# A change to a kernel

A Trainium2 kernel in raw Bass. Each change is traced through the code before it is run; then its result is given, and at the end why.

## The inputs

From the reference program:

~~~python
D_MODEL = 1024
BATCH = 1
SEQ = 512
DEPTH = 2
A_HEAD_DIM = 64
A_WIDTH = D_MODEL // 2
A_HEADS = A_WIDTH // A_HEAD_DIM
MOBA_BLOCK = 256
MOBA_TOPK = 3
MOBA_Q_CHUNK = 32
B_WIDTH = D_MODEL // 2
B_HEADS = 4
B_HEAD_DIM = B_WIDTH // B_HEADS
B_QKV_BLOCK = 4
B_CONV = 4
MLSTM_CHUNK = 64
C_WIDTH = D_MODEL
C_GROUPS = 8
C_CHUNK = 128
IN_WIDTH = 4 * A_WIDTH + 2 * B_WIDTH
MIX_WIDTH = A_WIDTH + B_WIDTH
N_EVEN = (DEPTH + 1) // 2
N_ODD = DEPTH // 2
NEG = -1e30
kernel_name = "hybrid_moba_mlstm_gmlp_block"
_drawn_inputs = setup_inputs
def setup_inputs(seed: int = 0) -> dict:
    key = jax.random.key(seed)
    ks = jax.random.split(key, 24)
    def nrm(k, shape, sc):
        return jax.random.normal(k, shape, jnp.float32) * sc
    nblk = B_WIDTH // B_QKV_BLOCK
    i_bias = nrm(ks[15], (N_EVEN, B_HEADS), 0.1)
    f_bias = jnp.linspace(3.0, 6.0, B_HEADS, dtype=jnp.float32)[None, :] + nrm(ks[16], (N_EVEN, B_HEADS), 0.1)
    return {
        "x": nrm(ks[0], (BATCH, SEQ, D_MODEL), 1.0),
        "c": nrm(ks[1], (BATCH, D_MODEL), 1.0),
        "ln_g": 1.0 + nrm(ks[2], (DEPTH, D_MODEL), 0.1),
        "ada_w": nrm(ks[3], (DEPTH, D_MODEL, 3 * D_MODEL), 0.5 * D_MODEL ** -0.5),
        "ada_b": nrm(ks[4], (DEPTH, 3 * D_MODEL), 0.02),
        "w_in": nrm(ks[5], (DEPTH, D_MODEL, IN_WIDTH), D_MODEL ** -0.5),
        "w_out": nrm(ks[6], (DEPTH, MIX_WIDTH, D_MODEL), MIX_WIDTH ** -0.5),
        "a_q_g": 1.0 + nrm(ks[7], (N_EVEN, A_HEAD_DIM), 0.1),
        "a_k_g": 1.0 + nrm(ks[8], (N_EVEN, A_HEAD_DIM), 0.1),
        "b_conv_w": nrm(ks[9], (N_EVEN, B_CONV, B_WIDTH), B_CONV ** -0.5),
        "b_conv_b": nrm(ks[10], (N_EVEN, B_WIDTH), 0.02),
        "b_wq": nrm(ks[11], (N_EVEN, nblk, B_QKV_BLOCK, B_QKV_BLOCK), B_QKV_BLOCK ** -0.5),
        "b_wk": nrm(ks[12], (N_EVEN, nblk, B_QKV_BLOCK, B_QKV_BLOCK), B_QKV_BLOCK ** -0.5),
        "b_wv": nrm(ks[13], (N_EVEN, nblk, B_QKV_BLOCK, B_QKV_BLOCK), B_QKV_BLOCK ** -0.5),
        "b_w_gates": nrm(ks[14], (N_EVEN, 3 * B_WIDTH, 2 * B_HEADS), (3 * B_WIDTH) ** -0.5),
        "b_b_gates": jnp.concatenate([i_bias, f_bias], axis=-1),
        "b_out_g": 1.0 + nrm(ks[17], (N_EVEN, B_WIDTH), 0.1),
        "b_skip": 1.0 + nrm(ks[18], (N_EVEN, B_WIDTH), 0.1),
        "c_ln_g": 1.0 + nrm(ks[19], (N_ODD, C_WIDTH), 0.1),
        "c_ln_b": nrm(ks[20], (N_ODD, C_WIDTH), 0.02),
        "c_ws": nrm(ks[21], (N_ODD, C_GROUPS, C_CHUNK, C_CHUNK), C_CHUNK ** -0.5),
        "c_bs": 1.0 + nrm(ks[22], (N_ODD, C_GROUPS, C_CHUNK), 0.1),
    }
def setup_inputs(seed=0):
    import zlib
    import numpy as np
    out = dict(_drawn_inputs(seed))
    spreads = {}
    factors = {'a_q_g': 8.0,
     'a_k_g': 8.0,
     'b_conv_b': 8.0,
     'b_out_g': 3.857,
     'b_skip': 6.013,
     'c_ln_g': 5.084,
     'c_ln_b': 39.653,
     'c_bs': 3.663}
    for name, (base, spread) in spreads.items():
        noise = np.random.default_rng([zlib.crc32(name.encode()), seed]).standard_normal(out[name].shape)
        drawn = base * np.exp(spread * noise) if base else spread * noise
        out[name] = jnp.asarray(drawn.astype(out[name].dtype))
    for name, factor in factors.items():
        out[name] = (out[name] * factor).astype(out[name].dtype)
    return out
~~~

## The kernel

This version passes the check below. Parts that the changes do not touch are left out, as marked.

~~~python
from contextlib import ExitStack
import concourse.bass as bass
from concourse import mybir
F32 = mybir.dt.float32
F32R = mybir.dt.float32r
BF16 = mybir.dt.bfloat16
ALU = mybir.AluOpType
ACT = mybir.ActivationFunctionType
AX_X = mybir.AxisListType.X
P = 128
D = 1024
T = 512
KT = D // P
NT = T // P
# ... lines 15 to 17 left out
DA = 64
MH = 4
# ... lines 20 to 22 left out
SPLIT = 2
# ... lines 24 to 38 stand in the diff
ADA_LATER = [(0, 4), (0, 5), (1, 2), (1, 3), (1, 0), (1, 1), (1, 4), (1, 5)]
ADA = ADA_FIRST + ADA_LATER
# ... lines 41 to 47 stand in the diff
    for w in range(1, NHALF):
        stream.append(("w", w))
        for n, after in ADA_LANDS.items():
# ... lines 51 to 60 left out
UNITS = [(2 * p + e, i, e) for p in range(AH // 2) for i in range(NT) for e in range(2)]
NU = len(UNITS)
S_ORDER = (0, 1, 3, 2)
PAD = 256
def PT_ON_ACT(u):
    return UNITS[u][1] == 3
# ... lines 67 to 78 stand in the diff
        def sb(name, shape, dt=F32):
            return ctx.enter_context(nc.sbuf_tensor(name, shape, dt))
        def sem(name):
            return ctx.enter_context(nc.semaphore(name))
        acc = [ctx.enter_context(nc.psum_tensor(f"acc{g}", [P, 512], F32)) for g in range(4)]
        work = [ctx.enter_context(nc.psum_tensor(f"work{g}", [P, 512], F32)) for g in range(4)]
# ... lines 85 to 90 left out
        xres = sb("xres", [P, NT, D])
        mid = sb("mid", [P, 4160])
        xc = sb("xc", [P, MH, T])
        conv = sb("conv", [P, MH, T])
        vals = sb("vals", [P, NT * MH * VP])
        num = sb("num", [P, NT * MH, VP])
        wts = sb("wts", [P, 1280])
        probs = sb("probs", [P, 3, T])
# ... lines 99 to 116 left out
        gt = sb("gt", [P, 12, 16])
# ... lines 118 to 120 left out
        qs = sb("qs", [P, 5, 64])
# ... lines 122 to 124 left out
        bx = mid[:, 0:4 * 515].rearrange("p (h t) -> p h t", h=4)
        k_raw = mid[:, 0:2048].rearrange("p (t n) -> p t n", t=NT)
        q_raw = mid[:, 2064:2064 + 2048].rearrange("p (t n) -> p t n", t=NT)
# ... lines 128 to 134 left out
        avals = vals[:, 0:2048].rearrange("p (t n) -> p t n", t=NT)
        wvt = wts[:, 0:512].rearrange("p (h c) -> p h c", h=4)
        ws_raw = num[:, 0:8, 0:P]
        lnb_bc = vals[:, 0:1024]
        bs_bc = gate_bc[:, :].rearrange("p (g t) -> p g t", g=8)
# ... lines 140 to 146 stand in the diff
        wqkv = wts[:, 640:688].rearrange("p (m h o) -> p m h o", m=3, h=4)
        wg_pad = num[:, :, :].rearrange("p a b -> p (a b)")[:, 1040:1424].rearrange("p (b r) -> p b r", r=32)
        tmp = conv
# ... lines 150 to 157 left out
        acc_freed_act, acc_freed_dve = sem("acc_freed_act"), sem("acc_freed_dve")
        rows_in, x_in, small_in, ws_in, wg_in = (sem("rows_in"), [sem(f"x_in{t}") for t in range(NT)],
                                                 sem("small_in"), sem("ws_in"), sem("wg_in"))
        consts, pool_step, dve_step, act_step = sem("consts"), sem("pool_step"), sem("dve_step"), sem("act_step")
        wg_zero, pool_prep = sem("wg_zero"), sem("pool_prep")
        rows_in_pool = sem("rows_in_pool")
        rows_t, cols_ready = sem("rows_t"), sem("cols_ready")
# ... lines 165 to 169 left out
        ada_evac, modc_psum, mod_ready = sem("ada_evac"), sem("modc_psum"), sem("mod_ready")
        gate_b_in, gate_psum, gate_ready = sem("gate_b_in"), sem("gate_psum"), sem("gate_ready")
        h_exact, h_hi, h_ready = sem("h_exact"), sem("h_hi"), sem("h_ready")
        conv_step, xc_ready = sem("conv_step"), sem("xc_ready")
# ... lines 174 to 186 left out
        q_evac, k_evac, qk_ss, qk_ln, k_norm = (sem("q_evac"), sem("k_evac"), sem("qk_ss"),
                                                        sem("qk_ln"), sem("k_norm"))
        sq_used = sem("sq_used")
        qt_zero, qt_psum, kt_psum, qt_ready, kt_ready = (sem("qt_zero"), sem("qt_psum"), sem("kt_psum"),
                                                         sem("qt_ready"), sem("kt_ready"))
        s_psum, bias_ready, exp_ready, p_ready, pt_psum, pt_dve, pt_act, o_psum = (
# ... lines 193 to 198 stand in the diff
        ss1_ready, var1_ready, ln1_ready, xn1_ready = (sem("ss1_ready"), sem("var1_ready"), sem("ln1_ready"),
# ... lines 200 to 209 left out
        x_view = x[0].rearrange("(t p) d -> p t d", p=P)
# ... lines 211 to 215 left out
        def half_done(eng, w):
            if w % 2:
# ... lines 218 to 224 stand in the diff
                eng.wait_ge(acc_freed_dve, 4 * before + g + 1)
            else:
                eng.wait_ge(acc_freed_act, 4 * (chunk - before) + g + 1)
# ... lines 228 to 231 left out
        def _(sp):
            for t in range(NT):
                sp.dma_start(xres[:, t, :], x_view[:, t, :]).then_inc(x_in[t], 16)
            for n, (kind, m) in enumerate(STREAM):
                if n >= RAW:
                    before = STREAM[n - RAW]
                    if before[0] == "ada":
                        sp.wait_ge(ada_used, before[1] + 1)
                    else:
                        sp.wait_ge(w_lo_ready, PARTS * (before[1] + 1))
                if kind == "ada":
                    layer, cc = ADA[m // 2]
                    src = ada_views[layer][:, KH * (m % 2):KH * (m % 2) + KH, CH * cc:CH * cc + CH]
                else:
# ... lines 246 to 255 stand in the diff
                    sp.wait_ge(out_ready, 4 * cc + t + 1)
                    sp.dma_start(out_view[:, t, CH * cc:CH * cc + CH],
                                 xres[:, t, CH * cc:CH * cc + CH]).then_inc(stored, 16)
            sp.wait_ge(stored, 16 * 8)
        @block.gpsimd
        def _(pool):
            count = [0]
            def link(ins):
                count[0] += 1
                ins.then_inc(pool_step, 1)
                pool.wait_ge(pool_step, count[0])
# ... lines 267 to 315 left out
            last.then_inc(pool_prep, 1)
            link(pool.memset(head_sel[:], 0.0))
            pool.affine_select(out=head_sel[:], in_=head_sel[:], compare_op=ALU.not_equal, fill=1.0, base=0,
                               pattern=[[-1, MH], [0, P]], channel_multiplier=1).then_inc(pool_prep, 1)
# ... lines 320 to 322 left out
                                        base=-32 * g, pattern=[[-1, 8]], channel_multiplier=1))
# ... lines 324 to 329 stand in the diff
                row = ada_row[:, n % 2, :]
# ... lines 331 to 338 left out
                for kh in range(2):
# ... lines 340 to 342 left out
                    if kh:
                        link(pool.tensor_tensor(row, row, raw[:, s, 0, :], ALU.add))
                        pool.tensor_tensor(row, row, raw[:, s, 1, :], ALU.add).then_inc(ada_used, 1)
                    else:
                        pool.tensor_tensor(row, raw[:, s, 0, :], raw[:, s, 1, :], ALU.add).then_inc(ada_used, 1)
                        pool.wait_ge(ada_used, 2 * n + 1)
# ... lines 349 to 356 stand in the diff
            for h in range(MH):
                for n, s in enumerate(S_ORDER):
                    pool.wait_ge(wt_mult, NT * h + n + 1)
                    blk = wts[:, OFF[s]:OFF[s] + P]
                    pool.affine_select(out=blk, in_=blk, compare_op=ALU.is_ge, fill=0.0, base=0,
                                       pattern=[[1, P]], channel_multiplier=-1).then_inc(wt_ready, 1)
            pool.wait_ge(st_psum, 4 * MH)
            pool.wait_ge(wt_ready, NT * MH)
            for e in range(2):
                if e:
                    pool.wait_ge(qt_zero, 1)
                pool.memset(xres[64 - 64 * e:P - 64 * e, :, CH * e:CH * e + CH], 0.0).then_inc(qt_zero, 1)
# ... lines 369 to 375 stand in the diff
        def _(pe):
            def group(w, g):
                chunk, kh = HALVES[w]
                layout, name = CHUNKS[chunk][4:6]
# ... lines 380 to 409 left out
            def ada_pair(n, bank):
                for kh in range(2):
                    s = landed(pe, ("ada", 2 * n + kh))
                    for j in range(4):
                        last = pe.matmul(bank[32 * j:32 * j + 32, :], c_pad[:, KH * kh + j, :], raw[:, s, j, :],
                                         start=kh == 0, stop=kh == 1, tile_position=(0, 32 * j))
                        if j == 3 and kh == 0:
                            last.then_inc(ada_used, 1)
                last.then_inc(ada_used, 1)
# ... lines 419 to 432 left out
            for t in range(NT):
                pe.wait_ge(xn_ready, t + 1)
                for hf in range(2):
# ... lines 436 to 438 left out
                    for q in range(4):
                        k = 4 * hf + q
                        last = pe.transpose(acc[n % 4][:, P * q:P * q + P], xres[:, t, P * k:P * k + P], ident[:, :])
                    last.then_inc(xt_psum, 1)
            pe.wait_ge(rows_in, 16 * 2)
            pe.wait_ge(rows_in_pool, 16 * 9)
# ... lines 445 to 454 stand in the diff
                for hf in range(2):
# ... lines 456 to 511 left out
            def cumulate():
# ... lines 513 to 516 left out
            def a_rows():
# ... lines 518 to 521 left out
            def m_cols():
# ... lines 523 to 541 left out
            def m_values_out(h):
                pe.wait_ge(wt_ready, NT * (h + 1))
                for t in range(NT):
                    bank = work[1 + t // 2]
                    at = 256 * (t % 2)
                    for s in range(t + 1):
                        o = OFF[s] + P * (t - s)
                        last = pe.matmul(bank[:, at:at + P + 1], wts[:, o:o + P], mvals[:, s, h, 0:P + 1],
                                         start=s == 0, stop=s == t)
                    if t % 2:
                        last.then_inc(pv_psum, 1)
# ... lines 553 to 559 stand in the diff
                    last = pe.transpose(work[3][:, P * t:P * t + P], num[:, 4 * t + h, 0:P], ident[:, :])
                last.then_inc(hbt_psum, 1)
            def qk_transposes(n):
                if n == 0:
                    pe.wait_ge(q_evac, 4)
                    pe.wait_ge(num_evac, 2 * MH)
                if n == 4:
                    pe.wait_ge(k_norm, 4)
                if 2 <= n < 6:
                    pe.wait_ge(qt_ready, n - 1)
                if n >= 6:
                    pe.wait_ge(kt_ready, n - 5)
                src = q_raw if n < 4 else k_raw
                p = n % 4
                for t in range(NT):
                    last = pe.transpose(work[n % 2][:, P * t:P * t + P], src[:, t, P * p:P * p + P], ident[:, :])
                last.then_inc(qt_psum if n < 4 else kt_psum, 1)
# ... lines 577 to 589 left out
            def p_transposes(u):
# ... lines 591 to 594 left out
                for j in range(i + 1):
                    last = pe.transpose(work[2][:, P * j:P * j + P], probs[:, u % 3, P * j:P * j + P], ident[:, :])
                last.then_inc(pt_psum, 1)
            def a_values(p):
# ... lines 599 to 608 stand in the diff
                        last = pe.matmul(work[3][64 * e:64 * e + 64, P * j:T], avals[:, j, DA * h:DA * h + DA],
# ... lines 610 to 641 left out
            def at(slot, job):
                extra.setdefault(slot, []).append(job)
            for t in range(NT):
                at((2, t), lambda t=t: m_values(t))
            for n in range(8):
# ... lines 647 to 663 stand in the diff
            for t, slot in enumerate(((15, 2), (15, 3), (16, 0), (16, 1))):
                at(slot, lambda t=t: h1_transposes(t))
# ... lines 666 to 672 stand in the diff
            for n in range(4, 12):
                at(ADA_USE_SLOT[n], lambda n=n: ada_use(n))
# ... lines 675 to 682 left out
        def _(act_e):
            count = [0]
            def link(ins):
                count[0] += 1
                ins.then_inc(act_step, 1)
                act_e.wait_ge(act_step, count[0])
            def copy(dst, src):
                return nc.scalar.activation(dst, src, ACT.Copy)
            def rsqrt(y, v, ready, n, done):
                act_e.wait_ge(ready, n)
                link(nc.scalar.activation(y, v, ACT.Ln))
                nc.scalar.activation(y, y, ACT.Exp, scale=-0.5).then_inc(done, 1)
# ... lines 695 to 737 left out
            def at(slot, job):
                todo.setdefault(slot, []).append(job)
            def acc_wait(w, g):
                act_e.wait_ge(acc_ready, 4 * (w // 2) + g + 1)
# ... lines 742 to 746 left out
            def bx_out(g):
                acc_wait(1, g)
                copy(bx[:, g, 3:3 + T], acc[g][:, :]).then_inc(acc_freed_act, 1)
            def gate_act(w, g, k):
                acc_wait(w, g)
                nc.scalar.activation(act[:, k, :], acc[g][:, :], ACT.Silu).then_inc(acc_freed_act, 1)
            def mv_out(t):
                act_e.wait_ge(mv_psum, t + 1)
                if t == 0:
# ... lines 756 to 762 stand in the diff
                copy((mq if n < 4 else mk)[:, n % 4, :], work[n % 3][:, :]).then_inc(mqk_evac, 1)
            def gates_out():
                act_e.wait_ge(g_psum, 1)
                copy(gates_t[:, :], work[0][:, :]).then_inc(g_evac, 1)
            def gates_log():
                nc.scalar.preload_act_table_set(LNEXP)
                act_e.wait_ge(gt_abs, 1)
                link(nc.scalar.activation(gt[:, 3, :], gt[:, 2, :], ACT.Exp, scale=-1.0))
                nc.scalar.activation(gt[:, 3, :], gt[:, 3, :], ACT.Ln, bias=1.0).then_inc(gt_ln, 1)
            def guard():
# ... lines 773 to 780 left out
            def num_out(h):
                for a in range(2):
                    act_e.wait_ge(pv_psum, 2 * h + a + 1)
                    dst = num[:, :, :].rearrange("p (t h) v -> p t h v", t=NT)[:, 2 * a:2 * a + 2, h, 0:P + 1]
                    src = work[1 + a][:, :].rearrange("p (t v) -> p t v", t=2)[:, :, 0:P + 1]
                    copy(dst, src).then_inc(num_evac, 1)
            def qk_out(w, g, dst, evac):
                n = g + (4 if dst is k_raw else 0)
                acc_wait(w, g)
                copy(dst[:, g, :], acc[g][:, :]).then_inc(evac, 1)
                if n >= 2:
# ... lines 792 to 799 stand in the diff
                    r = slice(64 * e, 64 * e + 64)
                    last = nc.scalar.activation(qt[r, 2 * p + e, :], work[p % 2][r, :], ACT.Copy,
                                                scale=col("q_g", 0)[r])
                last.then_inc(qt_ready, 1)
            def attention(u):
                if u < NU:
                    h, i, e = UNITS[u]
                    n = P * (i + 1)
                    act_e.wait_ge(bias_ready, u + 1)
# ... lines 809 to 811 left out
                    nc.scalar.activation(probs[:, u % 3, 0:n], work[u % 2][:, 0:n], ACT.Exp, bias=mx[:, 1, u:u + 1],
                                         scale=qs[:, 4, q:q + 1], accum_out=rs[:, 0, u:u + 1]).then_inc(exp_ready, 1)
                v = u - LAG
                if 0 <= v < NU and PT_ON_ACT(v):
                    h, i, e = UNITS[v]
                    act_e.wait_ge(pt_psum, v + 1)
                    copy(probs_t[:, e, 0:i + 1, P * i:P * i + P],
                         work[2][:, 0:P * (i + 1)].rearrange("p (j q) -> p j q", j=i + 1)).then_inc(pt_act, 1)
                if u in YA_SPLIT:
                    y_hi_part(4 + YA_SPLIT[u])
# ... lines 822 to 828 stand in the diff
                nc.scalar.activation(probs[:, :, :].rearrange("p a b -> p (a b)")[:, 0:D], xres[:, t, :], ACT.Square,
                                     accum_out=rms[:, 0, 4 + t:5 + t]).then_inc(ss1_ready, 1)
                rsqrt(rms[:, 2, 4 + t:5 + t], rms[:, 1, 4 + t:5 + t], var1_ready, t + 1, ln1_ready)
            def h1_hi_part(t):
                act_e.wait_ge(h1_exact, KT * (t + 1))
                copy(act_hi[:, :, P * t:P * t + P], act[:, :, P * t:P * t + P]).then_inc(h1_hi, 1)
            def gelu_v(w, g):
                cc = (w - 17) // 2
                acc_wait(w, g)
# ... lines 838 to 847 left out
            def silu_z(w, g):
# ... lines 849 to 852 left out
                nc.scalar.activation(tmp[:, n % 4, :], acc[g][:, :], ACT.Silu).then_inc(acc_freed_act, 1)
            def z1_hi_part(k):
                half_done(act_e, 27)
                act_e.wait_ge(z1_exact, k + 1)
                copy(act_hi[:, k, :], act[:, k, :]).then_inc(z1_hi, 1)
# ... lines 858 to 860 left out
            at((0, 1), wm_out)
# ... lines 862 to 872 stand in the diff
                at((23, g), lambda g=g: gelu_u(23, g))
                at((25, g), lambda g=g: silu_z(25, g))
# ... lines 875 to 900 stand in the diff
# ... lines 901 to 920 left out
        def _(dve):
            v_e = nc.vector
            count = [0]
            def link(ins):
                count[0] += 1
                ins.then_inc(dve_step, 1)
                dve.wait_ge(dve_step, count[0])
# ... lines 928 to 940 left out
            def mod_out(n):
                layer, cc = ADA[n]
# ... lines 943 to 951 left out
            def gate_out(n):
                cc = ADA[n][1]
# ... lines 954 to 986 left out
            def at(slot, job):
                todo.setdefault(slot, []).append(job)
# ... lines 989 to 991 left out
            def sg_out():
                dve.wait_ge(small_in, 16 * 6)
                for a in range(2):
                    dve.wait_ge(sg_psum0, 4 * a + 4)
                    v_e.tensor_tensor(sg_add[:, 4 * a:4 * a + 4, :], work[a][:, :].rearrange("p (g t) -> p g t", g=4),
                                      bs_bc[:, 4 * a:4 * a + 4, :], ALU.add).then_inc(sg_ready, 1)
# ... lines 998 to 1001 left out
            def conv_tap(j, h):
                w = col("conv_w", 4 * j + h)
                if j == 0:
                    dve.wait_ge(acc_freed_act, h + 1)
# ... lines 1006 to 1012 stand in the diff
            def skip_part():
                dve.wait_ge(mqk_psum, 8)
                for h in range(MH):
# ... lines 1016 to 1027 left out
            def log_forget():
# ... lines 1029 to 1035 left out
            def a_cols():
# ... lines 1037 to 1039 left out
            def running_max():
# ... lines 1041 to 1049 left out
            def m_exponent():
                dve.wait_ge(mc_psum, 1)
                v_e.tensor_tensor(gt[:, 7, :], work[1][:, 0:16], gt[:, 5, :], ALU.subtract).then_inc(mc_ready, 1)
            def weights(h, part):
                if part == 0 and h:
                    dve.wait_ge(pv_psum, 2 * h)
                for n, s in enumerate(S_ORDER):
# ... lines 1057 to 1062 left out
                    v_e.scalar_tensor_tensor(out=wts[:, OFF[s]:OFF[s] + m], in0=work[bank][:, at_:at_ + m],
                                             scalar=float(P) ** -0.5, in1=expw[:, OFF[s]:OFF[s] + m], op0=ALU.mult,
                                             op1=ALU.mult).then_inc(wt_mult, 1)
            def head_stats(h):
# ... lines 1067 to 1071 left out
                    ins = v_e.bn_aggr(mv2[:, 4 * t + h, :], st6[:, 4 * t + h, :])
# ... lines 1073 to 1084 stand in the diff
                link(v_e.tensor_tensor(gt[:, 8, :], gt[:, 8, :], gt[:, 9, :], ALU.max))
                link(v_e.reciprocal(gt[:, 10, :], gt[:, 8, :]))
# ... lines 1087 to 1092 stand in the diff
                for t in range(NT):
                    v = k_raw[:, t, :].rearrange("p (h d) -> p h d", h=AH)
                    v_e.tensor_tensor(v, v, qs[:, 2, 32 + 8 * t:40 + 8 * t].unsqueeze(2).to_broadcast((P, AH, DA)),
                                      ALU.mult).then_inc(k_norm, 1)
            def hb_part():
                dve.wait_ge(mln_ready, 1)
# ... lines 1099 to 1104 left out
            def kt_out(p):
                dve.wait_ge(kt_psum, p + 1)
                v_e.tensor_scalar(kt[:, p, :], work[p % 2][:, :], col("k_g", 0), None, ALU.mult).then_inc(kt_ready, 1)
            def yb_out(h):
                dve.wait_ge(hbt_psum, h + 1)
                if h == 0:
                    dve.wait_ge(skip_done, 1)
# ... lines 1112 to 1118 stand in the diff
                    h, i, e = UNITS[u]
                    n = P * (i + 1)
                    q = 8 * i + h
                    dve.wait_ge(s_psum, u + 1)
                    link(v_e.reduce_max(mx[:, 0, u:u + 1], work[u % 2][:, 0:n], AX_X))
                    v_e.scalar_tensor_tensor(out=mx[:, 1, u:u + 1], in0=mx[:, 0, u:u + 1], scalar=-1.0,
                                             in1=qs[:, 4, q:q + 1], op0=ALU.mult, op1=ALU.mult).then_inc(bias_ready, 1)
# ... lines 1126 to 1140 left out
                if u in YA_SPLIT:
# ... lines 1142 to 1148 stand in the diff
                minus(act_lo[:, k, :], act[:, k, :], act_hi[:, k, :]).then_inc(y_ready, 1)
            def residual(w, g, done):
                cc = CHUNKS[HALVES[w][0]][2]
                dve.wait_ge(acc_ready, 4 * (w // 2) + g + 1)
                v_e.tensor_tensor(tmp[:, g, :], acc[g][:, :], gate_bc[:, CH * cc:CH * cc + CH],
                                  ALU.mult).then_inc(acc_freed_dve, 1)
                dve.wait_ge(acc_freed_dve, 4 * sum(n < HALVES[w][0] for n in DVE_CHUNKS) + g + 1)
# ... lines 1156 to 1171 left out
            def h1_part(t):
                dve.wait_ge(h1_psum, t + 1)
                dve.wait_ge(mod_ready, 8)
                for k in range(KT):
                    v_e.tensor_scalar(act[:, k, P * t:P * t + P], work[k // 4][:, P * (k % 4):P * (k % 4) + P],
                                      gain[:, 1, k:k + 1], mod[:, 1, k:k + 1], ALU.mult, ALU.add).then_inc(h1_exact, 1)
            def h1_lo_part(t):
                dve.wait_ge(h1_hi, t + 1)
                cs = slice(P * t, P * t + P)
# ... lines 1181 to 1187 stand in the diff
                    ins = v_e.bn_aggr(mv2[:, g, :], st6[:, 2 * g:2 * g + 2, :].rearrange("p a b -> p (a b)"))
                    link(ins)
            def cv_norm():
                v_e.tensor_scalar(rms[:, 1, 0:4], mv2[:, 0:4, 1], 1e-5, None, ALU.add).then_inc(cvar_ready, 1)
                dve.wait_ge(cln_ready, 1)
                refine(rms[:, 2, 0:4], rms[:, 1, 0:4], rms[:, 3, 0:4])
                for t in range(NT):
                    v_e.tensor_scalar(vg[:, t, :], vg[:, t, :], mv2[:, t, 0:1], rms[:, 2, t:t + 1], ALU.subtract,
                                      ALU.mult).then_inc(vn_ready, 1)
            def spatial_out(g):
                dve.wait_ge(sg_psum, g + 1)
                t3 = probs[:, g % 3, :].rearrange("p (t q) -> p t q", t=NT)
                link(v_e.scalar_tensor_tensor(out=t3, in0=work[g % 3][:, :].rearrange("p (t q) -> p t q", t=NT),
# ... lines 1201 to 1210 stand in the diff
                dve.wait_ge(z1_hi, k + 1)
                minus(act_lo[:, k, :], act[:, k, :], act_hi[:, k, :]).then_inc(z1_ready, 1)
            at((0, 2), sg_out)
# ... lines 1214 to 1223 stand in the diff
                at((22, g), lambda g=g: spatial_out(g))
                at((24, g), lambda g=g: spatial_out(4 + g))
                at((25, g), lambda g=g: z_out(g))
# ... lines 1227 to 1256 stand in the diff
            at((15, 2), lambda: h1_part(0))
# ... lines 1258 to 1296 left out
~~~

## The check

Each version is built for the chip and then run in the instruction-level simulator with its race detector on. The run must end, and the outputs must be finite and agree with the reference within bounds. A version can fail by a data race, a semaphore race, a deadlock, NaN or inf, wrong values, a read of memory that it has not written, or a refusal by the build. The simulator fills memory that was never written with NaN and refuses most reads of bytes that still belong to an earlier tile.

## Change 1, to the kernel above

~~~diff
--- before.py
+++ after.py
@@ -24,15 +24,16 @@
 PARTS = 2
 LNEXP = "natural_log_exp_and_others"
 CHUNKS = [
-    ("in", 0, 4, (0, 1), "feature", "bx"), ("in", 0, 3, (0, 1), "feature", "az"),
-    ("in", 0, 5, (0, 1), "feature", "bz"), ("in", 0, 0, (0, 1), "token", "aq"),
-    ("in", 0, 1, (0, 1), "token", "ak"), ("in", 0, 2, (0, 1), "token", "av"),
+    ("in", 0, 4, (0, 1), "feature", "bx"), ("in", 0, 5, (0, 1), "feature", "bz"),
+    ("in", 0, 0, (0, 1), "token", "aq"), ("in", 0, 1, (0, 1), "token", "ak"),
+    ("in", 0, 2, (0, 1), "token", "av"), ("in", 0, 3, (0, 1), "feature", "az"),
     ("out", 0, 0, (1, 0), "token", "y0"), ("out", 0, 1, (1, 0), "token", "y0"),
     ("in", 1, 2, (0, 1), "token", "cv"), ("in", 1, 3, (0, 1), "token", "cv"),
     ("in", 1, 0, (0, 1), "feature", "cu"), ("in", 1, 1, (0, 1), "feature", "cu"),
     ("in", 1, 4, (0, 1), "feature", "cz"), ("in", 1, 5, (0, 1), "feature", "cz"),
     ("out", 1, 0, (0, 1), "token", "y1"), ("out", 1, 1, (0, 1), "token", "y1"),
 ]
+BX, BZ, AQ, AK, AV, AZ, Y0, CV, CU, CZ = 0, 1, 2, 3, 4, 5, 6, 8, 10, 12
 HALVES = [(c, kh) for c in range(len(CHUNKS)) for kh in CHUNKS[c][3]]
 NHALF = len(HALVES)
 ADA_FIRST = [(0, 2), (0, 3), (0, 0), (0, 1)]
@@ -41,7 +42,7 @@
 GATE_ITEMS = [n for n, (_, cc) in enumerate(ADA) if cc >= 4]
 MOD_ITEMS = [n for n, (_, cc) in enumerate(ADA) if cc < 4]
 ADA_LANDS = {4: 1, 5: 2, 6: 4, 7: 5, 8: 10, 9: 11, 10: 14, 11: 16}
-ADA_USE_SLOT = {4: (2, 3), 5: (4, 2), 6: (5, 3), 7: (6, 3), 8: (10, 3), 9: (13, 0), 10: (17, 0), 11: (19, 0)}
+ADA_USE_SLOT = {4: (2, 3), 5: (4, 2), 6: (5, 3), 7: (6, 3), 8: (13, 0), 9: (13, 2), 10: (17, 0), 11: (19, 0)}
 def plan_stream():
     stream = [("ada", n) for n in range(2 * len(ADA_FIRST))]
     stream.insert(4, ("w", 0))
@@ -67,12 +68,15 @@
 LAG = 2
 ATT_SLOTS = {}
 _u = 0
-for _slot, _n in [((11, g), 2) for g in range(4)] + [((12, -1), 4), ((12, 0), 6), ((12, 1), 6), ((12, 2), 6)]:
-    ATT_SLOTS[_slot] = list(range(_u, min(_u + _n, NU + LAG)))
+for _slot, _n in zip([(9, 1), (9, 2), (9, 3)] + [(w, g) for w in (10, 11, 12) for g in range(4)][:11],
+                     (2, 2, 2, 2, 3, 2, 3, 2, 3, 2, 3, 3, 3, 3)):
+    ATT_SLOTS[_slot] = list(range(_u, _u + _n))
     _u += _n
+assert _u == NU + LAG + 1
+O_FIRST = 2
+HEAD_SLOT = 23
 YA_SPLIT = {8 * p + 11: p for p in range(3)} | {NU + LAG: 3}
 Y_ORDER = (4, 5, 6, 7, 0, 1, 2, 3)
-ATT_SLOTS[(12, 2)] = list(range(ATT_SLOTS[(12, 2)][0], NU + LAG + 1))
 def build(nc, x, c, ln_g, ada_w, ada_b, w_in, w_out, a_q_g, a_k_g, b_conv_w, b_conv_b, b_wq, b_wk, b_wv,
           b_w_gates, b_b_gates, b_out_g, b_skip, c_ln_g, c_ln_b, c_ws, c_bs, out):
     with ExitStack() as ctx:
@@ -140,7 +144,7 @@
         expw = probs[:, :, :].rearrange("p a b -> p (a b)")
         xn = xc[:, :, :].rearrange("p (a b) t -> p a (b t)", a=2)
         gates_t = conv[:, 3, :]
-        run = conv[0:4, 0:3, :].rearrange("p a t -> p (a t)").rearrange("p (b n) -> p b n", b=2)
+        run = probs[0:4, :, :].rearrange("p a t -> p (a t)").rearrange("p (b n) -> p b n", b=2)
         rows = probs[:, 2, 0:P]
         c_row = conv[0:KT, 0, 0:P]
         block_diag = wts[:, 512:640].rearrange("p (b o) -> p b o", o=4)
@@ -193,6 +197,7 @@
             sem("s_psum"), sem("bias_ready"), sem("exp_ready"), sem("p_ready"), sem("pt_psum"), sem("pt_dve"),
             sem("pt_act"), sem("o_psum"))
         mvar_ready, mln_ready = sem("mvar_ready"), sem("mln_ready")
+        az_exp, o_evac = sem("az_exp"), sem("o_evac")
         y_exact, y_hi, y_ready = sem("y_exact"), sem("y_hi"), sem("y_ready")
         x1_ready, h1_psum, h1_exact, h1_hi, h1_ready = (sem("x1_ready"), sem("h1_psum"), sem("h1_exact"),
                                                         sem("h1_hi"), sem("h1_ready"))
@@ -218,7 +223,7 @@
                 eng.wait_ge(acc_ready, 4 * (w // 2) + 4)
             else:
                 eng.wait_ge(even_half_done, w // 2 + 1)
-        DVE_CHUNKS = [n for n, ch in enumerate(CHUNKS) if ch[5] in ("y0", "y1")]
+        DVE_CHUNKS = [n for n, ch in enumerate(CHUNKS) if ch[5] in ("az", "y0", "y1")]
         def acc_free(eng, chunk, g):
             before = sum(n < chunk for n in DVE_CHUNKS)
             if chunk in DVE_CHUNKS:
@@ -246,10 +251,6 @@
                     chunk, kh = HALVES[m]
                     mat, layer, cc = CHUNKS[chunk][:3]
                     src = w_views[mat][layer][:, KH * kh:KH * kh + KH, CH * cc:CH * cc + CH]
-                    if m == 15:
-                        sp.wait_ge(s_psum, NU)
-                        for t in range(NT):
-                            sp.dma_start(xres[:, t, :], x_view[:, t, :]).then_inc(x_in[t], 16)
                 sp.dma_start(raw[:, n % RAW, :, :], src).then_inc(raw_in[n % RAW], 16)
             for cc in range(2):
                 for t in range(NT):
@@ -324,6 +325,8 @@
             pool.wait_ge(sg_psum0, 8)
             pool.memset(mvals[:, :, :, P:P + 1], 1.0).then_inc(pool_prep, 1)
             pool.memset(neg_m[:], 0.0).then_inc(pool_prep, 1)
+            pool.wait_ge(cols_ready, 1)
+            pool.memset(run[:, :, 0:PAD], 0.0).then_inc(pool_prep, 1)
             def gate_bias(layer):
                 pool.dma_start(gate_bc[:, :], ada_b[layer:layer + 1, 2 * D:3 * D].to_broadcast((P, D))).then_inc(gate_b_in, 16)
             def ada_sum(n):
@@ -349,8 +352,6 @@
             pool.wait_ge(sg_ready, 2)
             gate_bias(0)
             ada_sum(4)
-            pool.wait_ge(xc_ready, MH)
-            pool.memset(run[:, :, 0:PAD], 0.0).then_inc(pool_prep, 1)
             ada_sum(5)
             ada_sum(6)
             ada_sum(7)
@@ -369,7 +370,7 @@
             ada_sum(8)
             ada_sum(9)
             ada_sum(10)
-            pool.wait_ge(acc_freed_dve, 8)
+            acc_free(pool, Y0 + 1, 3)
             gate_bias(1)
             ada_sum(11)
         @block.tensor
@@ -445,10 +446,10 @@
             pe.transpose(work[0][:, 0:NROWS], rows[0:NROWS, :], ident[0:NROWS, 0:NROWS]).then_inc(rows_t, 1)
             ada_pair(1, work[3])
             for n in range(4):
+                if n >= 2:
+                    pe.wait_ge(mod_ready, n - 1)
+                    ada_pair(n, work[2 + n % 2])
                 mod_cols(n, work[2 + n % 2])
-                if n + 2 < 4:
-                    pe.wait_ge(mod_ready, n + 1)
-                    ada_pair(n + 2, work[2 + n % 2])
             def wm_transposes():
                 pe.wait_ge(pool_prep, 1)
                 pe.wait_ge(cols_ready, 1)
@@ -553,7 +554,7 @@
             def hb_transposes(h):
                 if h == 0:
                     pe.wait_ge(hb_ready, 1)
-                    pe.wait_ge(mod_ready, 7)
+                    pe.wait_ge(mod_ready, 6)
                 else:
                     pe.wait_ge(yb_part, h)
                 for t in range(NT):
@@ -599,10 +600,10 @@
                 pt_done(pe, 8 * p + 7)
                 pt_done(pe, 8 * p + 6)
                 if p == 0:
-                    pe.wait_ge(acc_freed_act, 24)
+                    acc_free(pe, AV, 3)
                     pe.wait_ge(yb_part, 4)
                 else:
-                    pe.wait_ge(y_exact, 4 + p)
+                    pe.wait_ge(o_evac, p)
                 for j in range(NT):
                     for e in range(2):
                         h = 2 * p + e
@@ -647,17 +648,17 @@
                 at((3, n // 2), lambda n=n: m_qk(n))
             at((4, 0), gates)
             at((4, 1), gates_tokens)
-            at((6, 1), cumulate)
-            at((6, 2), a_rows)
-            at((6, 3), m_cols)
+            at((4, 3), cumulate)
+            at((5, 0), a_rows)
+            at((5, 2), m_cols)
             for h in range(MH):
                 for n, job in enumerate((m_scores, m_scores2, m_values_out)):
-                    slot = 28 + 3 * h + n
+                    slot = HEAD_SLOT + 3 * h + n
                     at((slot // 4, slot % 4), lambda h=h, job=job: job(h))
-            for p in range(4):
-                at((10, p), lambda p=p: qk_transposes(2 * p))
-                at((10, p), lambda p=p: qk_transposes(2 * p + 1))
-                at((11, p), lambda p=p: hb_transposes(p))
+            for n in range(8):
+                at((8, 3) if n < 4 else (9, 0), lambda n=n: qk_transposes(n))
+            for p, slot in enumerate(((9, 2), (9, 2), (9, 3), (10, 0))):
+                at(slot, lambda p=p: hb_transposes(p))
             for slot, us in ATT_SLOTS.items():
                 for u in us:
                     at(slot, lambda u=u: attention(u))
@@ -666,7 +667,7 @@
             for g in range(8):
                 at((22 + g // 4, g % 4) if g < 4 else (24, g % 4), lambda g=g: spatial(g))
             bank3_free = {4: (mod_ready, 4), 5: (gate_ready, 1), 6: (gate_ready, 2), 7: (mod_ready, 5),
-                          8: (mod_ready, 6), 9: (y_exact, 8), 10: (mod_ready, 8), 11: (gate_ready, 3)}
+                          8: (o_evac, 4), 9: (mod_ready, 7), 10: (mod_ready, 8), 11: (gate_ready, 3)}
             def ada_use(n):
                 pe.wait_ge(*bank3_free[n])
                 (mod_cols if n in MOD_ITEMS else gate_row)(n, work[3])
@@ -756,7 +757,7 @@
                     act_e.wait_ge(pool_prep, 7)
                 copy(mvals[:, t, :, 0:P], work[t % 3][:, :].rearrange("p (h v) -> p h v", h=MH)).then_inc(mv_evac, 1)
             def xc_out(h):
-                act_e.wait_ge(conv_step, 12 + h + 1)
+                act_e.wait_ge(conv_step, 4 * h + 4)
                 nc.scalar.activation(xc[:, h, :], conv[:, h, :], ACT.Silu).then_inc(xc_ready, 1)
             def mqk_out(n):
                 act_e.wait_ge(mqk_psum, n + 1)
@@ -792,8 +793,18 @@
                     act_e.wait_ge(sq_used, n - 1)
                 nc.scalar.activation(conv[:, n % 2, :], acc[g][:, :], ACT.Square).then_inc(acc_freed_act, 1)
             def v_out(g):
+                acc_wait(9, g)
+                copy(avals[:, g, :], acc[g][:, :]).then_inc(acc_freed_act, 1)
+            def az_exp_out(g):
                 acc_wait(11, g)
-                copy(avals[:, g, :], acc[g][:, :]).then_inc(acc_freed_act, 1)
+                if g >= 2:
+                    acc_free(act_e, AZ, g - 2)
+                nc.scalar.activation(wts[:, 512 * (g % 2):512 * (g % 2) + 512], acc[g][:, :], ACT.Exp,
+                                     scale=-1.0).then_inc(az_exp, 1)
+            def x_again():
+                act_e.wait_ge(s_psum, NU)
+                for t in range(NT):
+                    act_e.dma_start(xres[:, t, :], x_view[:, t, :]).then_inc(x_in[t], 16)
             def qt_out(p):
                 act_e.wait_ge(qt_psum, p + 1)
                 for e in range(2):
@@ -822,7 +833,12 @@
             def y_hi_part(n):
                 k = Y_ORDER[n]
                 half_done(act_e, 11)
-                act_e.wait_ge(y_exact, n + 1)
+                if n < 4:
+                    act_e.wait_ge(y_exact, n + 1)
+                elif n - 4 < O_FIRST:
+                    acc_free(act_e, AZ, n - 4)
+                else:
+                    act_e.wait_ge(o_evac, n - 3)
                 copy(act_hi[:, k, :], act[:, k, :]).then_inc(y_hi, 1)
             def x1_square(t):
                 act_e.wait_ge(x1_ready, t + 1)
@@ -862,11 +878,10 @@
             for g in range(4):
                 at((1, g), lambda g=g: bx_out(g))
                 at((2, g), lambda g=g: mv_out(g))
-                at((3, g), lambda g=g: gate_act(3, g, g))
-                at((5, g), lambda g=g: gate_act(5, g, 4 + g))
-                at((7, g), lambda g=g: qk_out(7, g, q_raw, q_evac))
-                at((9, g), lambda g=g: qk_out(9, g, k_raw, k_evac))
-                at((11, g), lambda g=g: v_out(g))
+                at((3, g), lambda g=g: gate_act(3, g, 4 + g))
+                at((5, g), lambda g=g: qk_out(5, g, q_raw, q_evac))
+                at((7, g), lambda g=g: qk_out(7, g, k_raw, k_evac))
+                at((9, g), lambda g=g: v_out(g))
                 at((17, g), lambda g=g: gelu_v(17, g))
                 at((19, g), lambda g=g: gelu_v(19, g))
                 at((21, g), lambda g=g: gelu_u(21, g))
@@ -875,26 +890,28 @@
                 at((27, g), lambda g=g: silu_z(27, g))
             at((1, 3), lambda: nc.scalar.preload_act_table_set("silu_and_others"))
             for h in range(MH):
-                at((2, 3), lambda h=h: xc_out(h))
+                at((2, 0), lambda h=h: xc_out(h))
             for n in range(8):
                 at((3, n // 2), lambda n=n: mqk_out(n))
             at((4, 0), gates_out)
-            at((6, 0), gates_log)
-            at((6, 3), guard)
+            at((4, 2), gates_log)
+            at((5, 2), guard)
             for h in range(MH):
-                s0, s2 = 28 + 3 * h, 28 + 3 * h + 2
+                s0, s2 = HEAD_SLOT + 3 * h, HEAD_SLOT + 3 * h + 2
                 at((s0 // 4, s0 % 4), lambda h=h: m_exps(h))
                 at((s2 // 4, s2 % 4), lambda h=h: num_out(h))
-            at((10, 0), lambda: rsqrt(qs[:, 2, :], qs[:, 1, :], qk_ss, 1, qk_ln))
+            at((8, 0), lambda: rsqrt(qs[:, 2, :], qs[:, 1, :], qk_ss, 1, qk_ln))
             for p in range(4):
-                at((10, p // 2), lambda p=p: qt_out(p))
-            at((10, 1), lambda: rsqrt(gt[:, 9, :], gt[:, 8, :], mvar_ready, 1, mln_ready))
+                at((8, 3), lambda p=p: qt_out(p))
+            at((9, 0), lambda: rsqrt(gt[:, 9, :], gt[:, 8, :], mvar_ready, 1, mln_ready))
             for slot, us in ATT_SLOTS.items():
-                if slot == (12, -1):
-                    for n in range(4):
-                        at((11, 3), lambda n=n: y_hi_part(n))
                 for u in us:
                     at(slot, lambda u=u: attention(u))
+            for g in range(4):
+                at((11, g), lambda g=g: az_exp_out(g))
+            for n in range(4):
+                at((11, 3), lambda n=n: y_hi_part(n))
+            at((12, 2), x_again)
             at((15, 0), lambda: x1_square(0))
             at((15, 1), lambda: x1_square(1))
             at((15, 2), lambda: x1_square(2))
@@ -1006,7 +1023,7 @@
                     dve.wait_ge(pool_prep, 5)
                     ins = v_e.tensor_scalar(conv[:, h, :], bx[:, h, 0:T], w, col("conv_b", h), ALU.mult, ALU.add)
                 else:
-                    dve.wait_ge(conv_step, 4 * (j - 1) + h + 1)
+                    dve.wait_ge(conv_step, 4 * h + j)
                     ins = v_e.scalar_tensor_tensor(out=conv[:, h, :], in0=bx[:, h, j:j + T], scalar=w,
                                                    in1=conv[:, h, :], op0=ALU.mult, op1=ALU.add)
                 ins.then_inc(conv_step, 1)
@@ -1073,12 +1090,10 @@
                 if h == MH - 1:
                     link(ins)
             def square_sums(n):
-                dve.wait_ge(acc_freed_act, 12 + n + 1)
+                acc_free(dve, AQ + n // 4, n % 4)
                 v_e.tensor_reduce(qs[:, 0, 8 * n:8 * n + 8], conv[:, n % 2, :].rearrange("p (h d) -> p h d", h=AH),
                                   AX_X, ALU.add).then_inc(sq_used, 1)
-            def norms():
-                dve.wait_ge(sq_used, 8)
-                v_e.tensor_scalar(qs[:, 1, :], qs[:, 0, :], 1.0 / DA, 1e-6, ALU.mult, ALU.add).then_inc(qk_ss, 1)
+            def m_norms():
                 dve.wait_ge(guard_ready, 1)
                 link(v_e.scalar_tensor_tensor(out=gt[:, 8, :], in0=num[:, :, P], scalar=-1.0, in1=num[:, :, P],
                                               op0=ALU.mult, op1=ALU.max))
@@ -1087,6 +1102,9 @@
                 link(v_e.tensor_tensor(gt[:, 11, :], gt[:, 10, :], gt[:, 10, :], ALU.mult))
                 link(v_e.tensor_tensor(gt[:, 11, :], gt[:, 11, :], mv2[:, :, 1], ALU.mult))
                 v_e.tensor_scalar(gt[:, 8, :], gt[:, 11, :], 1e-5, None, ALU.add).then_inc(mvar_ready, 1)
+            def qk_norms():
+                dve.wait_ge(sq_used, 8)
+                v_e.tensor_scalar(qs[:, 1, :], qs[:, 0, :], 1.0 / DA, 1e-6, ALU.mult, ALU.add).then_inc(qk_ss, 1)
                 dve.wait_ge(qk_ln, 1)
                 refine(qs[:, 2, :], qs[:, 1, :], qs[:, 3, :])
                 link(v_e.tensor_scalar(qs[:, 4, :], qs[:, 2, :], float(DA) ** -0.5, None, ALU.mult))
@@ -1112,7 +1130,7 @@
                 v_e.scalar_tensor_tensor(out=xc[:, h, :], in0=work[3][:, :], scalar=col("out_g", h), in1=xc[:, h, :],
                                          op0=ALU.mult, op1=ALU.add).then_inc(yb_part, 1)
                 dve.wait_ge(yb_part, h + 1)
-                dve.wait_ge(acc_freed_act, 12)
+                acc_free(dve, BZ, 3)
                 v_e.tensor_tensor(act[:, 4 + h, :], act[:, 4 + h, :], xc[:, h, :], ALU.mult).then_inc(y_exact, 1)
             def attention(u):
                 if u < NU:
@@ -1142,7 +1160,21 @@
                     y_lo_part(4 + YA_SPLIT[u])
             def ya_out(p):
                 dve.wait_ge(o_psum, p + 1)
-                v_e.tensor_tensor(act[:, p, :], work[3][:, :], act[:, p, :], ALU.mult).then_inc(y_exact, 1)
+                if p < O_FIRST:
+                    v_e.tensor_copy(act[:, p, :], work[3][:, :]).then_inc(o_evac, 1)
+                else:
+                    acc_free(dve, AZ, p)
+                    v_e.tensor_tensor(act[:, p, :], work[3][:, :], act[:, p, :], ALU.mult).then_inc(o_evac, 1)
+            def az_out(p):
+                dve.wait_ge(az_exp, p + 1)
+                e = wts[:, 512 * (p % 2):512 * (p % 2) + 512]
+                link(v_e.tensor_scalar(e, e, 1.0, None, ALU.add))
+                link(v_e.reciprocal(e, e))
+                if p < O_FIRST:
+                    dve.wait_ge(o_evac, p + 1)
+                    link(v_e.tensor_tensor(act[:, p, :], act[:, p, :], e, ALU.mult))
+                    e = act[:, p, :]
+                v_e.tensor_tensor(act[:, p, :], acc[p][:, :], e, ALU.mult).then_inc(acc_freed_dve, 1)
             def y_lo_part(n):
                 k = Y_ORDER[n]
                 dve.wait_ge(y_hi, n + 1)
@@ -1181,7 +1213,7 @@
                 minus(act_lo[:, :, cs], act[:, :, cs], act_hi[:, :, cs]).then_inc(h1_ready, 1)
             def cv_stats(w, g):
                 cc = (w - 17) // 2
-                dve.wait_ge(acc_freed_act, 24 + 4 * cc + g + 1)
+                acc_free(dve, CV + cc, g)
                 ins = v_e.bn_stats(st6[:, 2 * g + cc, :], vg[:, g, CH * cc:CH * cc + CH])
                 if cc:
                     link(ins)
@@ -1201,10 +1233,10 @@
                                               scalar=col("c_ln_g", g),
                                               in1=sg_add[:, g:g + 1, :].to_broadcast((P, NT, P)), op0=ALU.mult,
                                               op1=ALU.add))
-                dve.wait_ge(acc_freed_act, 32 + g + 1)
+                acc_free(dve, CU + g // 4, g % 4)
                 v_e.tensor_tensor(act[:, g, :], act[:, g, :], probs[:, g % 3, :], ALU.mult).then_inc(us_ready, 1)
             def z_out(n):
-                dve.wait_ge(acc_freed_act, 40 + n + 1)
+                acc_free(dve, CZ + n // 4, n % 4)
                 dve.wait_ge(us_ready, n + 1)
                 v_e.tensor_tensor(act[:, n, :], act[:, n, :], tmp[:, n % 4, :], ALU.mult).then_inc(z1_exact, 1)
             def z1_lo_part(k):
@@ -1214,10 +1246,10 @@
             at((1, 0), wvt_out)
             at((1, 2), eff_out)
             for g in range(4):
-                at((1, g), lambda g=g: conv_tap(0, g))
-                at((7, g), lambda g=g: square_sums(g))
-                at((9, g), lambda g=g: square_sums(4 + g))
-                at((11, g), lambda g=g: yb_out(g))
+                for j in range(4):
+                    at((1, g), lambda g=g, j=j: conv_tap(j, g))
+                at((5, g), lambda g=g: square_sums(g))
+                at((7, g), lambda g=g: square_sums(4 + g))
                 at((13, g), lambda g=g: residual(13, g, None))
                 at((17, g), lambda g=g: cv_stats(17, g))
                 at((19, g), lambda g=g: cv_stats(19, g))
@@ -1227,30 +1259,31 @@
                 at((27, g), lambda g=g: z_out(4 + g))
                 at((29, g), lambda g=g: residual(29, g, out_ready))
                 at((31, g), lambda g=g: residual(31, g, out_ready))
-            for j in range(1, 4):
-                for h in range(MH):
-                    at((1, 3), lambda j=j, h=h: conv_tap(j, h))
+            for p, slot in enumerate(((9, 2), (9, 2), (9, 3), (10, 0))):
+                at(slot, lambda p=p: yb_out(p))
             at((4, 0), skip_part)
             at((4, 1), gates_add)
-            at((6, 0), log_forget)
-            at((6, 1), a_cols)
-            at((6, 2), running_max)
-            at((6, 3), m_exponent)
+            at((4, 2), log_forget)
+            at((4, 3), a_cols)
+            at((5, 0), running_max)
+            at((5, 2), m_exponent)
             for h in range(MH):
-                s0 = 28 + 3 * h
+                s0 = HEAD_SLOT + 3 * h
                 at((s0 // 4, s0 % 4), lambda h=h: weights(h, 0))
                 at(((s0 + 1) // 4, (s0 + 1) % 4), lambda h=h: weights(h, 1))
                 at(((s0 + 2) // 4, (s0 + 2) % 4), lambda h=h: head_stats(h))
-            at((10, 0), norms)
-            at((10, 1), hb_part)
+            at((8, 0), qk_norms)
+            at((8, 3), m_norms)
+            at((9, 0), hb_part)
             for p in range(4):
-                at((10, 2 + p // 2), lambda p=p: kt_out(p))
+                at((9, 0), lambda p=p: kt_out(p))
             for slot, us in ATT_SLOTS.items():
-                if slot == (12, -1):
-                    for n in range(4):
-                        at((11, 3), lambda n=n: y_lo_part(n))
                 for u in us:
                     at(slot, lambda u=u: attention(u))
+            for g in range(4):
+                at((11, g), lambda g=g: az_out(g))
+            for n in range(4):
+                at((11, 3), lambda n=n: y_lo_part(n))
             for t in range(3):
                 at((15, t), lambda t=t: residual(15, t, x1_ready))
                 at((15, t), lambda t=t: x1_norm(t))
~~~

### Trace

1. The diff, hunk by hunk.
- CHUNKS: the order becomes bx, bz, aq, ak, av, az, y0..., with named indices AZ = 5 and Y0 = 6.
- ADA_USE_SLOT: items 8 and 9 move to (13, 0) and (13, 2).
- ATT_SLOTS: 14 slots from (9, 1) to (12, 2); O_FIRST = 2, HEAD_SLOT = 23; YA_SPLIT is context only.
- `run` moves from conv to probs[0:4]; semaphores az_exp and o_evac are new; DVE_CHUNKS gains "az".
- SP: the x reload leaves; ACT gains `x_again`. Pool: the run memset moves and its wait becomes cols_ready 1, and the gate_bias wait changes.
- PE: ada_pair order, the mod_ready 6 wait, the bank waits of a_values, the slots of cumulate, a_rows, m_cols, heads, qk and hb transposes, and bank3_free.
- ACT: xc_out count, v_out at w = 9, az_exp_out into wts halves, the waits of y_hi_part, slots.
- DVE: conv_tap order, acc_free waits, norms split, ya_out writing o_evac, new az_out, slots.

2. Chunk counts. DVE_CHUNKS is [5, 6, 7, 14, 15]. `acc_free(eng, AZ, g)` has before = 0, so it waits for acc_freed_dve >= g + 1. Y0 + 1 with g = 3 waits for 4 * 2 + 4 = 12, which is three DVE chunks. AV with g = 3 waits for acc_freed_act >= 4 * 4 + 4 = 20: bx, bz, aq, ak, av. CV waits for 4 * (8 - 3) + g + 1 = 21 + g. The counts agree with the producers.

3. conv_tap. The order is now (j, h) with h outer, so tap j of h is increment 4h + j + 1. Tap j >= 1 waits for 4h + j, exactly its predecessor. xc_out(h) waits for 4h + 4, the last tap of h. Both are right.

4. ada_pair. At n = 2 PE waits for mod_ready >= 1, and at n = 3 for 2; banks work[2] and work[3] alternate, and mod item n - 2 used the same bank. Each wait covers the reader of its bank.

5. `run` in probs. Does the memset hit `rows = probs[:, 2, 0:P]`? PAD = 256 of each 768-column half covers flat columns 0:256 and 768:1024, whereas rows lie at 1024:1152. The memset also waits for cols_ready. It follows neg_m on Pool, so the earlier pool_prep counts of 5 and 7 keep their meaning. The exact waits of running_max are left out.

6. wts under az_exp_out. ACT writes wts[:, 0:512] and [:, 512:1024] from slot (11, 0). The last head is at 23 + 9 + 2 = 34, slot (8, 2), where ACT's num_out(3) waits for pv_psum 8, after PE's last reads of wts. Reuse at g = 2 waits for acc_freed_dve >= 1, which az_out(0) gives after its last read. DVE reads acc[p] only after az_exp p + 1, so ACT and DVE do not meet in that bank. The SBUF operands are fp32 and the engines may read PSUM.

7. Transposes. PE's qk_transposes(0..3) at (8, 3) need q_evac 4 from (5, g) and num_evac 8 from (8, 2); qt_out at (8, 3) drains them. For n = 4, k_norm comes from DVE's qk_norms at (8, 0), whose qk_ln is issued by ACT at (8, 0). There is no cycle there. hb_transposes(0) at (9, 2) waits for mod_ready 6: items 0 to 3, 6 and 7, the last used at (6, 3). That is reachable.

8. Attention slots by hand. The counts 2, 2, 2, 2, 3, 2, 3, 2, 3, 2, 3, 3, 3, 3 sum to 35 = NU + LAG + 1. Units: (9, 1): 0–1; (9, 2): 2–3; (9, 3): 4–5; (10, 0): 6–7; (10, 1): 8–10; (10, 2): 11–12; (10, 3): 13–15; (11, 0): 16–17; (11, 3): 23–25; (12, 2): 32–34. The assertion holds.

9. What else hangs on u? `YA_SPLIT = {8 * p + 11: p for p in range(3)} | {NU + LAG: 3}` is unchanged: 11→0, 19→1, 27→2, 34→3. ACT's attention(u) ends with `if u in YA_SPLIT: y_hi_part(4 + YA_SPLIT[u])`. In the old plan u = 11 stood in (12, -1), after all of w = 11. It now stands in (10, 2).

10. Does y_hi_part(4) have its inputs at (10, 2)? Its first wait is `half_done(act_e, 11)`. Since 11 is odd, this is acc_ready >= 4 * 5 + 4 = 24, that is, the last bank of AZ's second half, PE's group (11, 3). Its second wait has n - 4 = 0 < O_FIRST, so `acc_free(act_e, AZ, 0)` waits for acc_freed_dve >= 1.

11. Who gives acc_freed_dve 1? AZ is the first DVE chunk, so only az_out(0), DVE slot (11, 0). It begins with `dve.wait_ge(az_exp, p + 1)`, az_exp >= 1. The only increment of az_exp is in az_exp_out, which ACT runs from (11, 0), behind (10, 2) in its own stream. A wait on an engine's stream holds everything later in it. ACT therefore waits for DVE, and DVE for an ACT instruction that ACT has not reached. No other printed line increments either semaphore.

12. Can something let ACT through early? acc_freed_dve's other producers are the residuals from w = 13 on, later still. The first wait fails too: PE must pass scores 14 to 25 before group (11, 3), and those alternate work[0] and work[1], which ACT empties with exp. exp(12) is behind the blocked y_hi_part(4). PE's lines for that wait are left out, but step 11 does not need them. DVE at u = 11 also calls y_lo_part(4), which waits for y_hi 5, while y_hi_part(0..3) are only at (11, 3).

13. Remaining places. x_again at ACT (12, 2) waits for s_psum 32, which would be sound if reached. bank3_free 8 waits for o_evac 4, given by ya_out(3), also later. ya_out writes act[:, p, :], and with az now last, slots 0 and 1 of act are otherwise unused before it in the printed lines. No certain earlier race shows in printed code.

14. Weighing. The cycle ACT (10, 2) → acc_freed_dve 1 → az_exp 1 → ACT (11, 0) is met on every schedule, whatever the values. Possible races in hidden lines before slot 10 are only possible. The forecast is a hang at ACT's attention(11).

Verdict before the run: it deadlocks (chance of passing: 4 in 100).

### Result

The version deadlocked.

~~~text
DeadlockException: Deadlock detected!
simulate(): machine quiescent with 17 timeline(s) still parked — deadlock:
  core 0 I-124: parked on SemWait { wait: SyncWait { sync_type: semaphore, id: 106, ant_name: Some("w_lo_ready"), wait_mode: sem_ge_imm, wait_value: Some(26), wait_reg: None }, receive_overhead_ns: 0 }
  core 0 I-1507: parked on SemWait { wait: SyncWait { sync_type: semaphore, id: 198, ant_name: Some("p_ready"), wait_mode: sem_ge_imm, wait_value: Some(12), wait_reg: None }, receive_overhead_ns: 12 }
  core 0 I-3265: parked on SemWait { wait: SyncWait { sync_type: semaphore, id: 108, ant_name: Some("acc_ready"), wait_mode: sem_ge_imm, wait_value: Some(24), wait_reg: None }, receive_overhead_ns: 4 }
  core 0 I-403: parked on SemWait { wait: SyncWait { sync_type: semaphore, id: 142, ant_name: Some("modc_psum"), wait_mode: sem_ge_imm, wait_value: Some(7), wait_reg: None }, receive_overhead_ns: 8 }
  core 0 I-4119: parked on SemWait { wait: SyncWait { sync_type: semaphore, id: 208, ant_name: Some("y_hi"), wait_mode: sem_ge_imm, wait_value: Some(5), wait_reg: None }, receive_overhead_ns: 7 }
[cut]
~~~

## Trying a fix

Steps 9 to 12 found this fault: I-3265 is ACT's acc_ready 24 in y_hi_part(4) at u = 11, and I-4119 is DVE's y_hi 5 in y_lo_part(4). A repair can place these parts after (11, 3), in rising order; new keys in YA_SPLIT serve both engines.

~~~diff
--- before.py
+++ after.py
@@ -76,5 +76,5 @@
 O_FIRST = 2
 HEAD_SLOT = 23
-YA_SPLIT = {8 * p + 11: p for p in range(3)} | {NU + LAG: 3}
+YA_SPLIT = {26 + p: p for p in range(3)} | {NU + LAG: 3}
 Y_ORDER = (4, 5, 6, 7, 0, 1, 2, 3)
 def build(nc, x, c, ln_g, ada_w, ada_b, w_in, w_out, a_q_g, a_k_g, b_conv_w, b_conv_b, b_wq, b_wk, b_wv,
~~~

Units 26, 27 and 28 stand in (12, 0), behind az_exp_out, az_out and the parts 0 to 3 in (11, 3), so acc_ready 24 and acc_freed_dve 2 come without them and y_hi counts in order. Part 6 needs o_evac 3, likely given at unit 26 or 27. The risk is a race or wait that the hang hid: the wts halves, x_again, item 8 at (13, 0). The printed counts there agree, so a pass is more likely than not. Chance of passing: 77 in 100.

The patched version passed the check.

The pass confirms that the hang is gone and that no second fault shows in the simulator; the patched version was not run on a chip. The patch cures the fault. Parts 4 and 5 give up their places at units 11 and 19, which could not work. Part 6 moves from unit 27 to 28 within (12, 0), because the table holds one part per unit and parts 4 and 5 take units 26 and 27. That `o_evac` 3 comes at unit 26 or 27 was a guess at left-out lines.

## Why change 1 failed

The rule is in the code: a wait holds all later work of its engine, so a job may wait only for things that do not depend on later work in the same stream. Before the change, unit 11 stood in (12, -1), and both engines queued parts 0 to 3 at (11, 3), ahead of it. The debugging page of the Trainium skill names unsatisfiable waits as a cause of hangs, so a chip would hang too (not run).

The trace in hindsight. Steps 8 to 11 decided it: unit 11 in (10, 2), with both waits of `y_hi_part(4)` impossible there. Step 11 is false in "No other printed line increments either semaphore": `residual` also increments `acc_freed_dve`, as step 12 then says. Step 14 takes the `acc_freed_dve` cycle as the one met; the message has a park on `acc_ready` 24, the earlier wait, which step 12 treated as secondary. Step 12's "PE must pass scores 14 to 25" rested on left-out PE lines, and its range should end at 22, since units 23 to 25 come behind group (11, 3); the message shows a park on `p_ready` 12. The pass of the patched version settles the doubt about the moved `run` and its hidden waits only as far as the simulator goes.

To carry over. When work units move to earlier slots, recompute every table keyed by unit number, and check that each job it triggers waits only for things that do not depend, even through another engine, on work that its own engine issues later.
